# A change to a kernel

A Trainium2 kernel in Tile for eight cores. Each change is traced through the code before it is run; then its result is given, and at the end why.

## The inputs

From the reference program:

~~~python
D_MODEL = 2048
BATCH = 1
SEQ = 512
DEPTH = 1
HEAD_DIM = 128
N_HEADS_A = D_MODEL // 256
N_KV_A = max(1, N_HEADS_A // 4)
N_HEADS_B = D_MODEL // 256
GRID_W = 64
NA_ROWS = 8
NA_COLS = 16
Q_BLOCK = 128
ROPE_THETA = 10000.0
ROPE_AXIS_DIM = HEAD_DIM // 2
D_FF = -(-(8 * D_MODEL) // (3 * 256)) * 256
NORM_EPS = 1e-6
IN_SPLITS = (
    N_HEADS_A * HEAD_DIM,
    N_KV_A * HEAD_DIM,
    N_KV_A * HEAD_DIM,
    N_HEADS_B * HEAD_DIM,
    N_HEADS_B * HEAD_DIM,
    N_HEADS_B * HEAD_DIM,
    D_MODEL,
    D_MODEL,
)
D_IN = sum(IN_SPLITS)
kernel_name = "hybrid_gqa_natten_gated_encoder_block"
_drawn_inputs = setup_float32
def setup_float32(seed: int = 0) -> dict:
    key = jax.random.key(0)
    ks = jax.random.split(key, 20)
    f32 = jnp.float32
    D = D_MODEL
    def w(k, shape, fan_in):
        return jax.random.normal(k, shape, f32) * (fan_in ** -0.5)
    def gain(k, shape):
        return 1.0 + 0.05 * jax.random.normal(k, shape, f32)
    return {
        "x": jax.random.normal(ks[0], (BATCH, SEQ, D), f32),
        "c": jax.random.normal(ks[1], (BATCH, D), f32),
        "w_ada": w(ks[2], (DEPTH, D, 6 * D), D) * 0.5,
        "b_ada": 0.02 * jax.random.normal(ks[3], (DEPTH, 6 * D), f32),
        "norm1_w": gain(ks[4], (DEPTH, D)),
        "w_in": w(ks[5], (DEPTH, D, D_IN), D),
        "q_norm_w": gain(ks[6], (DEPTH, HEAD_DIM)),
        "k_norm_w": gain(ks[7], (DEPTH, HEAD_DIM)),
        "nat_rpb": 0.1 * jax.random.normal(ks[8], (DEPTH, N_HEADS_B, 2 * NA_ROWS - 1, 2 * NA_COLS - 1), f32),
        "w_oa": w(ks[9], (DEPTH, N_HEADS_A * HEAD_DIM, D), N_HEADS_A * HEAD_DIM),
        "w_ob": w(ks[10], (DEPTH, N_HEADS_B * HEAD_DIM, D), N_HEADS_B * HEAD_DIM),
        "w_out": w(ks[11], (DEPTH, D, D), D),
        "norm2_w": gain(ks[12], (DEPTH, D)),
        "w_ffn_gate": w(ks[13], (DEPTH, D, D_FF), D),
        "w_ffn_up": w(ks[14], (DEPTH, D, D_FF), D),
        "w_ffn_down": w(ks[15], (DEPTH, D_FF, D), D_FF),
        "final_w": gain(ks[16], (D,)),
    }
def setup_float32(seed=0):
    import zlib
    import numpy as np
    out = dict(_drawn_inputs(seed))
    spreads = {}
    factors = {'b_ada': 3.074,
     'norm1_w': 8.0,
     'q_norm_w': 8.0,
     'k_norm_w': 8.0,
     'nat_rpb': 8.0,
     'norm2_w': 3.782}
    for name, (base, spread) in spreads.items():
        noise = np.random.default_rng([zlib.crc32(name.encode()), seed]).standard_normal(out[name].shape)
        drawn = base * np.exp(spread * noise) if base else spread * noise
        out[name] = __import__('jax').numpy.asarray(drawn.astype(out[name].dtype))
    for name, factor in factors.items():
        out[name] = (out[name] * factor).astype(out[name].dtype)
    return out
def setup_inputs():
    return {k: jnp.asarray(v).astype(jnp.bfloat16) for k, v in setup_float32(0).items()}
~~~

## The kernel

This version passes the check below. Parts that the changes do not touch are left out, as marked.

~~~python
import numpy as np
import ml_dtypes
import concourse.bass as bass
from concourse import mybir
ALL8 = ("core_a", "core_b", "hbm")
BF = mybir.dt.bfloat16
HF = mybir.dt.float16
F32 = mybir.dt.float32
AF = mybir.ActivationFunctionType
OP = mybir.AluOpType
AX = mybir.AxisListType
EPS = 1e-6
NEG = -1e30
def input_shard_spec():
    return {
        "x": (None, None, ALL8),
        "norm1_w": (None, ALL8),
        "norm2_w": (None, ALL8),
        "final_w": (ALL8,),
        "nat_rpb": (None, ALL8, None, None),
        "w_oa": (None, None, ALL8),
        "w_ob": (None, None, ALL8),
# ... lines 23 to 27 left out
def _tables():
    tp = np.arange(512)
    col, row = tp // 8, tp % 8
    inv = 10000.0 ** (-np.arange(0, 64, 2, dtype=np.float64) / 64)
    ang = np.concatenate([row[:, None] * inv[None], col[:, None] * inv[None]], axis=-1)
    cs = np.stack([np.cos(ang), np.sin(ang)], 0).astype(np.float32)
    cs = cs.reshape(2, 4, 128, 64).transpose(2, 0, 1, 3).copy()
    perm = np.zeros((128, 128), np.float32)
    for i in range(16):
        for r in range(8):
            perm[(15 - i) * 8 + r, i * 8 + r] = 1.0
    shift = np.zeros((128, 128), np.float32)
    for i in range(64):
        shift[64 + i, i] = 1.0
    mask = np.full((128, 896), NEG, np.float32)
    for blk, (o, kc0, n) in {0: (0, 0, 32), 1: (256, 0, 48), 3: (640, 32, 32)}.items():
        for i in range(16):
            c = 16 * blk + i
            lo = min(max(c - 8, 0), 48)
            for j in range(n):
                if lo <= kc0 + j < lo + 16:
                    for r in range(8):
                        mask[(15 - i) * 8 + r, o + j * 8:o + j * 8 + 8] = 0.0
    cb = np.concatenate([np.eye(128), perm, shift, mask], axis=1).astype(ml_dtypes.bfloat16)
    return cs, cb
def kernel(tc, ins, outs):
    nc = tc.nc
    G = [list(range(8))]
    cs_np, cb_np = _tables()
    cs_d = nc.inline_tensor(cs_np, name="cs_tab")
    cb_d = nc.inline_tensor(cb_np, name="cb_tab")
    idf_d = nc.inline_tensor(np.eye(128, dtype=np.float32), name="idf_tab")
    fl_np = np.zeros((2, 128, 2), np.float32)
    fl_np[0, :, 0] = 1.0
# ... lines 62 to 65 left out
    with (
# ... lines 67 to 69 left out
        tc.tile_pool(name="dr", bufs=1, space=bass.MemoryType.DRAM) as dp,
        tc.manual_schedule(engines={mybir.EngineType.PE, mybir.EngineType.SP, mybir.EngineType.DVE, mybir.EngineType.Activation, mybir.EngineType.Pool}),
    ):
        def mm_ps(name):
            return pp.tile([128, 512], F32, name=name, tag="mm", bufs=4)
        def tr_ps(name, dt=BF):
            return pp.tile([128, 1024], dt, name=name, tag="tr", bufs=2)
        def sm_ps(name):
            return pp.tile([128, 512], F32, name=name, tag="sm", bufs=2)
        def group(*dsts):
            cm = tc.collective(replica_groups=G, shared_outs=list(dsts), sems=len(dsts))
            return [cm, cm.__enter__(), 0]
        def send(g, dst, src):
            recv = g[1].sems[g[2]]
            g[2] += 1
            inc = g[1].remote_dma_broadcast_einops(dst, src, remote_sem=recv, repeat="R p f -> S p R f")
            g[1].wait_inc(recv, inc, acquire=[dst])
        def done(g):
            g[0].__exit__(None, None, None)
        def after(dma, src):
            tc.add_manual_dep(dma.ins, src.ins.name, mybir.DependencyInfo(mybir.DependencyClass.Sync, mybir.DependencyReason.DATA), reason="queue order")
        def rsqrt_mean(out_ap, in_ap, inv_n):
            nc.vector.tensor_scalar(out=in_ap, in0=in_ap, scalar1=inv_n, scalar2=EPS, op0=OP.mult, op1=OP.add)
            nc.gpsimd.tensor_tensor(out=out_ap, in0=in_ap, in1=mhalf[:, 0:in_ap.shape[1]], op=OP.pow)
        w_gu = big.tile([128, 16, 1408], BF, name="w_gu", offset=0)
        adaG = big.tile([128, 16, 256], BF, name="adaG", offset=45056)
        adaS = big.tile([128, 2, 16, 256], BF, name="adaS", offset=61440)
        w_oab = big.tile([128, 2, 8, 256], BF, name="w_oab", offset=77824)
        w_o = big.tile([128, 16, 256], BF, name="w_o", offset=86016)
        wG = big.tile([128, 2, 16, 256], BF, name="wG", offset=94208)
        ada1 = big.tile([128, 2, 16, 256], BF, name="ada1", offset=110592)
        wA = big.tile([128, 16, 384], BF, name="wA", offset=126976)
        hT = big.tile([128, 2, 8, 512], HF, name="hT", offset=139264)
        xn = big.tile([128, 4, 256], HF, name="xn", offset=155648)
        hs = [big.tile([128, 2, 256], HF, name=f"hs{h}", offset=157696 + 1024 * h) for h in range(2)]
        hq = big.tile([128, 16, 128], HF, name="hq", offset=166912)
        kvall = big.tile([128, 8, 256], HF, name="kvall", offset=171008)
        c_sb = pool.tile([128, 16], BF, name="c_sb")
        bnrow = pool.tile([1, 8, 256], BF, name="bnrow")
        cst = pool.tile([128, 1280], BF, name="cst")
        idf = pool.tile([128, 128], F32, name="idf")
        ident16 = pool.tile([128, 128], HF, name="ident16")
        cs = pool.tile([128, 2, 4, 64], F32, name="cs")
        wqk = pool.tile([128, 256], BF, name="wqk")
        fw = pool.tile([128, 256], BF, name="fw")
        xs = pool.tile([128, 4, 256], BF, name="xs")
        mhalf = pool.tile([128, 16], F32, name="mhalf")
        nc.vector.memset(mhalf[:], -0.5)
        ones = pool.tile([1, 128], BF, name="ones")
        nc.vector.memset(ones[:], 1.0)
        dummy = pool.tile([128, 1], F32, name="dummy")
        nc.scalar.activation(out=dummy[:], in_=mhalf[:, 0:1], func=AF.Square)
        rt = pool.tile([128, 15], BF, name="rt")
        nc.vector.memset(rt[:], 0.0)
        ident = cst[:, 0:128]
        permr = cst[:, 128:256]
        shift = cst[:, 256:384]
        mask = cst[:, 384:1280]
        xv = ins["x"][0].rearrange("(r c) d -> c r d", r=8)
        for b in range(4):
            (nc.sync if b % 2 == 0 else nc.scalar).dma_start(out=xs[:, b, :], in_=xv[16 * b:16 * b + 16])
# ... lines 131 to 133 left out
        pid = nc.sync.partition_id()
# ... lines 135 to 139 left out
        w_ada = ins["w_ada"][0].rearrange("(p a) n -> p a n", p=128)
        def ld_ada(dst, o):
            return nc.sync.dma_start(out=dst, in_=w_ada[:, :, bass.ds(pid * 256 + 2048 * o, 256)])
        ld_ada(ada1[:, 1], 0)
        ssq = pool.tile([128, 4], F32, name="ssq")
        sq_last = []
        for b in range(4):
            junk = pool.tile([128, 256], BF, name=f"junk{b}", tag="junk", bufs=2)
            sq_last.append(nc.scalar.activation(out=junk[:], in_=xs[:, b, :], func=AF.Square, accum_out=ssq[:, b:b + 1]))
        after(ld_ada(ada1[:, 0], 1), sq_last[3])
        nc.sync.dma_start(out=bnrow[:, 6, :], in_=ins["norm1_w"][:, :])
        nc.sync.dma_start(out=bnrow[:, 7, :], in_=ins["norm2_w"][:, :])
        nc.sync.dma_start(out=bnrow[:, 0:6, :], in_=ins["b_ada"][:, :].rearrange("o (j n) -> o j n", j=6)[:, :, bass.ds(pid * 256, 256)])
        ssqa = pool.tile([128, 8, 4], F32, name="ssqa")
        gA = group(ssqa[:], hT[:, 0], hT[:, 1], kvall[:])
        send(gA, ssqa[:], ssq[:])
        cact = pool.tile([128, 16], HF, name="cact")
        nc.scalar.activation(out=cact[:], in_=c_sb[:], func=AF.Silu)
        nc.scalar.activation(out=dummy[:], in_=mhalf[:, 0:1], func=AF.Sigmoid)
        ps_c = sm_ps("ps_c")
        for j in (0, 1, 3, 4, 5, 6, 7):
            for m in range(2):
                nc.tensor.matmul(ps_c[:, 2 * j + m:2 * j + m + 1], lhsT=bnrow[0:1, j, 128 * m:128 * m + 128], rhs=ones[0:1, 0:1], start=True, stop=True)
        bn = pool.tile([128, 8, 2], F32, name="bn")
        for a, e in ((0, 4), (6, 16)):
            nc.vector.tensor_copy(out=bn[:].rearrange("p j m -> p (j m)")[:, a:e], in_=ps_c[:, a:e])
        def modcol(name, w):
            ps = sm_ps(f"ps_{name}")
            for m in range(2):
                for k in range(16):
                    nc.tensor.matmul(ps[:, m:m + 1], lhsT=w[:, k, 128 * m:128 * m + 128], rhs=cact[:, k:k + 1], start=(k == 0), stop=(k == 15))
            return ps
        ms = pool.tile([128, 4], F32, name="ms")
        nc.vector.tensor_reduce(out=ms[:], in_=ssqa[:].rearrange("p r b -> p b r"), axis=AX.X, op=OP.add)
        rs1 = pool.tile([128, 4], F32, name="rs1")
        rsqrt_mean(rs1[:], ms[:], 1.0 / 2048)
        ps_s = modcol("sh1", ada1[:, 1])
        sh1 = pool.tile([128, 2], F32, name="sh1")
        nc.vector.tensor_tensor(out=sh1[:], in0=ps_s[:, 0:2], in1=bn[:, 0, :], op=OP.add)
# ... lines 179 to 187 left out
        ps = modcol("sc1", ada1[:, 0])
        A1 = pool.tile([128, 2], F32, name="A1")
# ... lines 190 to 199 left out
        def ld(dst, col, w, a0=0, a1=16):
            return nc.sync.dma_start(out=dst, in_=w_in[:, a0:a1, bass.ds(col, w)])
# ... lines 202 to 207 left out
        fl = pool.tile([128, 2], F32, name="fl")
# ... lines 209 to 213 left out
        Mt = dp.tile([8, 128, 8], BF, name="Mt")
        for r in range(8):
            nc.sync.dma_start(out=Mt[r], in_=rt[:, 7 - r:15 - r])
        bt = pool.tile([128, 384], BF, name="bt", tag="bt")
# ... lines 218 to 221 left out
        def h_rhs(h, k):
            return hT[:, h, k // 2, 256 * (k % 2):256 * (k % 2) + 256]
        def h_tok(b, k):
            o = 256 * (k % 2) + 128 * (b % 2)
            return hT[:, b // 2, k // 2, o:o + 128]
        sg = pool.tile([128, 2, 2, 512], BF, name="sg")
        def gate(g, h):
            for m in range(2):
                ps = mm_ps(f"ps_g{g}{h}{m}")
                for k in range(16):
                    nc.tensor.matmul(ps[:, 0:256], lhsT=wG[:, g, k, 128 * m:128 * m + 128], rhs=h_rhs(h, k), start=(k == 0), stop=(k == 15))
                nc.scalar.activation(out=sg[:, g, m, 256 * h:256 * h + 256], in_=ps[:, 0:256], func=AF.Sigmoid)
# ... lines 234 to 236 left out
        wB = big.tile([128, 16, 384], BF, name="wB", offset=110592)
# ... lines 238 to 243 left out
        csq = pool.tile([128, 2, 64], F32, name="csq")
        nc.vector.tensor_scalar(out=csq[:, 0], in0=cs[:, 0, bass.ds(qv, 1), :].rearrange("p o d -> p (o d)"), scalar1=fl[:, 0:1], scalar2=fl[:, 1:2], op0=OP.mult, op1=OP.add)
        nc.vector.tensor_scalar(out=csq[:, 1], in0=cs[:, 1, bass.ds(qv, 1), :].rearrange("p o d -> p (o d)"), scalar1=fl[:, 0:1], scalar2=None, op0=OP.mult)
        wq = pool.tile([128, 256], F32, name="wq")
        nc.vector.tensor_scalar(out=wq[:, 128:256], in0=wqk[:, 128:256], scalar1=fl[:, 0:1], scalar2=fl[:, 1:2], op0=OP.mult, op1=OP.add)
        nc.vector.tensor_scalar(out=wq[:, 0:128], in0=wqk[:, 0:128], scalar1=128.0 ** -0.5, scalar2=None, op0=OP.mult)
        ps = mm_ps("ps_kv")
        for k in range(16):
            nc.tensor.matmul(ps[:, 0:256], lhsT=hq[:, k, :], rhs=wA[:, k, 128:384], start=(k == 0), stop=(k == 15))
        kvs = pool.tile([128, 2, 64, 2], HF, name="kvs")
        sqk = pool.tile([128, 2], F32, name="sqk")
        for j in range(2):
            jk = pool.tile([128, 256], BF, name=f"jkk{j}", tag="junk", bufs=2)
            nc.scalar.activation(out=jk[:, 0:128], in_=ps[:, 128 * j:128 * j + 128], func=AF.Square, accum_out=sqk[:, j:j + 1])
        rqk = pool.tile([128, 2], F32, name="rqk")
        rsqrt_mean(rqk[:], sqk[:], 1.0 / 128)
        nc.vector.tensor_scalar(out=rqk[:], in0=rqk[:], scalar1=fl[:, 0:1], scalar2=fl[:, 1:2], op0=OP.mult, op1=OP.add)
        kn = big.tile([128, 2, 64, 2], F32, name="kn", offset=160768)
        k0 = big.tile([128, 2, 64, 2], F32, name="k0", offset=161792)
        k1 = big.tile([128, 2, 64, 2], F32, name="k1", offset=162816)
# ... lines 264 to 274 left out
        def nr1(ps_ap, name):
            sq = pool.tile([128, 1], F32, name=f"sq{name}", tag="sq", bufs=3)
            jk = pool.tile([128, 256], BF, name=f"jk{name}", tag="junk", bufs=2)
            nc.scalar.activation(out=jk[:, 0:128], in_=ps_ap, func=AF.Square, accum_out=sq[:])
            rq = pool.tile([128, 1], F32, name=f"rq{name}", tag="rq", bufs=3)
            rsqrt_mean(rq[:], sq[:], 1.0 / 128)
            return ps_ap, rq, name
        def nr2(st, w_ap, c_ap, s_ap):
            ps_ap, rq, name = st
            qn = big.tile([128, 64, 2], F32, name=f"qn{name}", tag="qn", bufs=2, offset=163840)
            nc.vector.scalar_tensor_tensor(out=qn[:].rearrange("p a t -> p (a t)"), in0=ps_ap, scalar=rq[:], in1=w_ap, op0=OP.mult, op1=OP.mult)
            t0 = big.tile([128, 64, 2], F32, name=f"t0{name}", tag="t0", bufs=2, offset=164864)
            t1 = big.tile([128, 64, 2], F32, name=f"t1{name}", tag="t1", bufs=2, offset=165888)
            qr = pool.tile([128, 64, 2], HF, name=f"qr{name}", tag="qr", bufs=5)
# ... lines 289 to 294 left out
        qT = pool.tile([128, 512], HF, name="qT")
        qr = []
        st = []
        def q2(b):
            qr.append(nr2(st[b], wq[:, 0:128], cs[:, 0, b, :], cs[:, 1, b, :]))
# ... lines 300 to 307 left out
        after(ld(wB[:, :, 256:384], pid * 128 + 1536 + 2048, 128), kv_last)
        nc.sync.dma_start(out=w_oab[:, 0], in_=ins["w_oa"][0].rearrange("(h p) n -> p h n", p=128))
        nc.sync.dma_start(out=w_oab[:, 1], in_=ins["w_ob"][0].rearrange("(h p) n -> p h n", p=128))
        ld_ada(adaS[:, 1], 4)
        nc.sync.dma_start(out=w_o[:], in_=ins["w_out"][0].rearrange("(k p) n -> p k n", p=128))
        ld_ada(adaG[:], 2)
        ld_ada(adaS[:, 0], 3)
        nc.scalar.activation(out=dummy[:], in_=mhalf[:, 0:1], func=AF.Exp)
        BM = big.tile([128, 896], BF, name="BM", offset=53248)
        nc.vector.tensor_tensor(out=BM[:, 0:256], in0=bt[:, 128:384], in1=mask[:, 0:256], op=OP.add)
        nc.vector.tensor_tensor(out=BM[:, 256:640], in0=bt[:], in1=mask[:, 256:640], op=OP.add)
        nc.vector.tensor_tensor(out=BM[:, 640:896], in0=bt[:, 0:256], in1=mask[:, 640:896], op=OP.add)
        qkB = pool.tile([128, 2, 512], HF, name="qkB")
        vB = pool.tile([128, 4, 128], BF, name="vB")
        psb = {}
        def projB(j, h):
            if h == 0:
                psb[j] = mm_ps(f"ps_b{j}")
            ps = psb[j]
            for k in range(16):
                nc.tensor.matmul(ps[:, 256 * h:256 * h + 256], lhsT=wB[:, k, 128 * j:128 * j + 128], rhs=h_rhs(h, k), start=(k == 0), stop=(k == 15))
            nc.scalar.mul(out=qkB[:, j, 256 * h:256 * h + 256], in_=ps[:, 256 * h:256 * h + 256], mul=(128.0 ** -0.5 if j == 0 else 1.0))
        P = {}
        def softmax(ps, w, name):
            nm = pool.tile([128, 1], F32, name=f"nm{name}", tag="nm", bufs=4)
            nc.vector.tensor_reduce(out=nm[:], in_=ps[:, 0:w], axis=AX.X, op=OP.max, negate=True)
            pe = big.tile([128, 512], BF, name=f"pe{name}", tag="pe", bufs=4, offset=156672)
            sm = pool.tile([128, 1], F32, name=f"sm{name}", tag="smx", bufs=4)
            nc.scalar.activation(out=pe[:, 0:w], in_=ps[:, 0:w], func=AF.Exp, bias=nm[:], accum_out=sm[:])
            P[name] = (pe, sm, w)
        def softmax2(name):
            pe, sm, w = P[name]
            ri = pool.tile([128, 1], F32, name=f"ri{name}", tag="ri", bufs=4)
            nc.vector.reciprocal(ri[:], sm[:])
            nc.vector.tensor_scalar(out=pe[:, 0:w], in0=pe[:, 0:w], scalar1=ri[:], scalar2=None, op0=OP.mult)
        KB = [(0, 256, 0), (0, 384, 256), (128, 384, 256), (256, 256, 640)]
        KT = {"A": [[0, 1, 2, 3]] * 4, "B": [[0, 1], [0, 1, 2], [1, 2, 3], [2, 3]]}
        kT = pool.tile([128, 4, 128], HF, name="kT")
        vA = pool.tile([128, 4, 128], HF, name="vA")
        def SA(b):
            ps = mm_ps(f"ps_sa{b}")
            nc.tensor.matmul(ps[:], lhsT=qT[:, 128 * b:128 * b + 128], rhs=kT[:].rearrange("p q t -> p (q t)"), start=True, stop=True)
            softmax(ps, 512, f"A{b}")
        def SB(b):
            k0, w, o = KB[b]
            ps = mm_ps(f"ps_sb{b}")
            nc.tensor.matmul(ps[:, 0:w], lhsT=qkB[:, 0, 128 * b:128 * b + 128], rhs=qkB[:, 1, k0:k0 + w], start=True, stop=False)
            nc.tensor.matmul(ps[:, 0:w], lhsT=permr, rhs=BM[:, o:o + w], start=False, stop=True)
            softmax(ps, w, f"B{b}")
        PTs, psy = {}, {}
        def TP(hd, b):
            n = len(KT[hd][b])
            pt = tr_ps(f"pt_{hd}{b}")
            for i in range(n):
                nc.tensor.transpose(pt[:, 128 * i:128 * i + 128], P[f"{hd}{b}"][0][:, 128 * i:128 * i + 128], ident)
            PT = big.tile([128, 512], BF, name=f"PT{hd}{b}", tag="PT", bufs=3, offset=160768)
            nc.scalar.copy(out=PT[:, 0:128 * n], in_=pt[:, 0:128 * n])
            PTs[hd, b] = PT
        def PVm(hd, b):
            if b == 0:
                psy[hd] = sm_ps(f"ps_y{hd}")
            v = vA if hd == "A" else vB
            kt = KT[hd][b]
            for i, t in enumerate(kt):
                nc.tensor.matmul(psy[hd][:, 128 * b:128 * b + 128], lhsT=v[:, t, :], rhs=PTs[hd, b][:, 128 * i:128 * i + 128],
                                 start=(i == 0), stop=(i == len(kt) - 1))
        ps_v = []
        def VB(b):
            if b == 0:
                ps_v.append(sm_ps("ps_vb"))
            for k in range(16):
                nc.tensor.matmul(ps_v[0][:, 128 * b:128 * b + 128], lhsT=h_tok(b, k), rhs=wB[:, k, 256:384], start=(k == 0), stop=(k == 15))
            if b % 2 == 1:
                nc.scalar.copy(out=vB[:, b - 1:b + 1].rearrange("p b d -> p (b d)"), in_=ps_v[0][:, 128 * b - 128:128 * b + 128])
        yA = pool.tile([128, 512], BF, name="yA")
        yB = pool.tile([128, 512], BF, name="yB")
        yAall = big.tile([128, 8, 512], BF, name="yAall", offset=94208)
        yBall = big.tile([128, 8, 512], BF, name="yBall", offset=102400)
        mall = [big.tile([128, 8, 512], BF, name=f"mall{h}", offset=122880 + 8192 * h) for h in range(2)]
        gB = group(yAall[:], yBall[:], mall[0][:], mall[1][:])
        projB(0, 0)
        pt = tr_ps("pt_q", HF)
        for b in range(4):
            nc.tensor.transpose(pt[:, 128 * b:128 * b + 128], qr[b], ident16[:])
        nc.vector.tensor_copy(out=qT[:], in_=pt[:, 0:512])
        projB(0, 1)
        krv = big.tile([128, 4, 128], HF, name="krv", offset=55296)
# ... lines 395 to 428 left out
        zall = [big.tile([128, 8, 516], BF, name=f"zall{h}", offset=139264 + 8256 * h) for h in range(2)]
        wg_d = ins["w_ffn_gate"][0].rearrange("(k p) n -> p k n", p=128)
        wu_d = ins["w_ffn_up"][0].rearrange("(k p) n -> p k n", p=128)
        def ld_g(lo, hi):
            return nc.sync.dma_start(out=w_gu[:, :, lo:hi], in_=wg_d[:, :, lo:hi])
        def ld_u(lo, hi, o=768):
            return nc.sync.dma_start(out=w_gu[:, :, o + lo:o + hi], in_=wu_d[:, :, lo:hi])
        TP("B", 0)
# ... lines 437 to 441 left out
        A2 = pool.tile([128, 2], F32, name="A2")
        ps = modcol("sc2", adaS[:, 1])
# ... lines 444 to 457 left out
        tA = big.tile([128, 2, 512], BF, name="tA", offset=110592)
# ... lines 459 to 465 left out
        for h in range(2):
            mT = big.tile([128, 2, 256], BF, name=f"mT{h}", offset=112640 + 1024 * h)
            for m in range(2):
# ... lines 469 to 471 left out
                tB = big.tile([128, 256], BF, name=f"tB{h}{m}", tag="tBb", bufs=2, offset=114688)
# ... lines 473 to 479 left out
        g12 = pool.tile([128, 512], F32, name="g12")
# ... lines 481 to 484 left out
        nc.scalar.copy(out=g12[:, 0:256], in_=psg[:, 0:256])
        x1 = big.tile([128, 4, 256], F32, name="x1", offset=164864)
        zs = [big.tile([128, 2, 258], BF, name=f"zs{h}", offset=168960 + 1056 * h) for h in range(2)]
        pso, x1bs = {}, {}
        z_last = {}
        def O(b):
# ... lines 491 to 495 left out
            tt = pool.tile([128, 256], F32, name=f"tt{b}", tag="tB", bufs=2)
            nc.vector.tensor_tensor(out=tt[:], in0=ps[:, 0:256], in1=g12[:, 0:256], op=OP.mult)
            x1b = big.tile([128, 256], BF, name=f"x1b{b}", tag="x1b", bufs=2, offset=171072)
            nc.vector.tensor_tensor(out=x1b[:], in0=tt[:], in1=xs[:, b, :], op=OP.add)
            nc.vector.tensor_tensor(out=x1[:, b, :], in0=tt[:], in1=xs[:, b, :], op=OP.add)
            jk = pool.tile([128, 256], BF, name=f"jo{b}", tag="junk", bufs=2)
# ... lines 502 to 504 left out
        def ZT(b):
            h, bb = b // 2, b % 2
            pt = tr_ps(f"pt_z{b}")
            for m in range(2):
                nc.tensor.transpose(pt[:, 128 * m:128 * m + 128], x1bs[b][:, 128 * m:128 * m + 128], ident)
            nc.vector.tensor_scalar(out=zs[h][:, 0, 128 * bb:128 * bb + 128], in0=pt[:, 0:128], scalar1=A2[:, 0:1], scalar2=None, op0=OP.mult)
            z_last[b] = nc.scalar.activation(out=zs[h][:, 1, 128 * bb:128 * bb + 128], in_=pt[:, 128:256], func=AF.Copy, scale=A2[:, 1:2])
        r2ws = {}
        def RST(h):
            m2 = pool.tile([128, 2], F32, name=f"m2{h}")
            zv = zall[h][:].rearrange("p r (b c) -> p b r c", b=2)[:, :, :, 257]
            nc.vector.tensor_reduce(out=m2[:], in_=zv, axis=AX.X, op=OP.add)
            r2 = pool.tile([128, 2], F32, name=f"r2{h}")
            rsqrt_mean(r2[:], m2[:], 1.0 / 2048)
            r2w = big.tile([128, 2, 128], F32, name=f"r2w{h}", tag="r2w", offset=78336)
            nc.vector.tensor_copy(out=r2w[:], in_=r2[:].unsqueeze(2).to_broadcast([128, 2, 128]))
            r2ws[h] = (r2w, big.tile([128, 256], F32, name=f"rsb{h}", offset=79360 + 1024 * h))
        def RSB(h):
            r2w, rb = r2ws[h]
            ps_r = sm_ps(f"ps_r{h}")
            for bb in range(2):
                nc.tensor.matmul(ps_r[:, 128 * bb:128 * bb + 128], lhsT=r2w[:, bb, :], rhs=idf[:], start=True, stop=True)
            nc.vector.tensor_copy(out=rb[:], in_=ps_r[:, 0:256])
# ... lines 528 to 530 left out
        ps = modcol("sh2", adaS[:, 0])
# ... lines 532 to 542 left out
        bias = pool.tile([128, 11], F32, name="bias")
        hp_last = {}
        def gemm(h, n):
            ps = mm_ps(f"ps_f{h}{n}")
            w = 257 if h == 0 else 256
            for k in range(16):
                o = 258 * (k % 2)
                nc.tensor.matmul(ps[:, 0:w], lhsT=w_gu[:, k, 128 * n:128 * n + 128], rhs=zall[h][:, k // 2, o:o + w], start=(k == 0), stop=(k == 15))
            return ps
        def cbias(h, n, ps):
            if h == 0:
                nc.vector.tensor_copy(out=bias[:, n:n + 1], in_=ps[:, 256:257])
        pend = []
        def tail(h, hp):
            ps_s = sm_ps(f"ps_s{h}")
            ub, sl = pend.pop()
            nc.tensor.matmul(ps_s[:, 0:256], lhsT=shift, rhs=ub[:], start=True, stop=True)
            hp_last[h, 2] = nc.vector.tensor_tensor(out=hp[:, 1, :], in0=ps_s[:, 0:256], in1=sl[:], op=OP.mult)
        def FF(h, j, hp, mid=None):
            q = j % 2
            pg = gemm(h, j)
            if mid is not None:
                mid()
            if j == 0:
                if h == 0:
                    RST(0)
                pu = gemm(h, 6)
                RSB(h)
            rb = r2ws[h][1]
            tg = big.tile([128, 256], F32, name=f"tg{h}{j}", tag="tg", bufs=2, offset=71680)
            cbias(h, j, pg)
            nc.vector.tensor_tensor(out=tg[:], in0=pg[:, 0:256], in1=rb[:], op=OP.mult)
            sl = big.tile([128, 256], F32, name=f"sl{h}{j}", tag="sl", bufs=2, offset=73728)
            nc.scalar.activation(out=sl[:], in_=tg[:], func=AF.Silu, bias=bias[:, j:j + 1])
            if j < 5:
                if j:
                    pu = gemm(h, 6 + j)
                cbias(h, 6 + j, pu)
                tu = big.tile([128, 256], F32, name=f"tu{h}{j}", tag="tu", bufs=2, offset=75776)
                nc.vector.tensor_tensor(out=tu[:], in0=pu[:, 0:256], in1=rb[:], op=OP.mult)
                hp_last[h, j // 2] = nc.vector.scalar_tensor_tensor(out=hp[:, q, :], in0=tu[:], scalar=bias[:, 6 + j:7 + j], in1=sl[:], op0=OP.add, op1=OP.mult)
            else:
                ub = big.tile([128, 256], BF, name=f"ub{h}", tag="ub", offset=77824)
                nc.vector.tensor_scalar(out=ub[:], in0=tg[:], scalar1=bias[:, j:j + 1], scalar2=None, op0=OP.add)
                pend.append((ub, sl))
        adaG2 = big.tile([128, 16, 256], BF, name="adaG2", offset=86016)
        Gt = dp.tile([2, 128], F32, name="Gt")
        def g2row():
            ps = modcol("g2", adaG2)
            g2c = pool.tile([128, 2], F32, name="g2c")
            nc.vector.tensor_tensor(out=g2c[:], in0=ps[:, 0:2], in1=bn[:, 5, :], op=OP.add)
            with nc.allow_non_contiguous_dma("small"):
                nc.sync.dma_start(out=Gt[:].rearrange("m p -> p m"), in_=g2c[:])
            g_ap = Gt[:]
            nc.sync.dma_start(out=g12[:, 256:512], in_=bass.AP(tensor=g_ap.tensor, offset=g_ap.offset, ap=[[0, 128], [1, 256]]))
        def zt3():
            ZT(3)
            send(gZ, zall[1][:], zs[1][:].rearrange("p m t -> p (m t)"))
            done(gZ)
            after(ld_g(512, 704), z_last[3])
            ld_u(640, 704, 64)
            ld_ada(adaG2[:], 5)
        w_d = big.tile([128, 8, 5, 256], BF, name="w_d", offset=45056)
        w_dt = big.tile([128, 8, 256], BF, name="w_dt", offset=65536)
        nc.vector.memset(w_dt[64:128], 0.0)
        wd = ins["w_ffn_down"][0].rearrange("(r n) d -> n r d", r=8)
        def newhp(h, p):
            return big.tile([128, 2, 256], BF, name=f"hp{h}{p}", tag="hp", bufs=2, offset=69632)
        def sendhp(h, p, hp):
            send(gC, hid[h][p][:], hp[:].rearrange("p q t -> p (q t)"))
        def ld_d(j):
            return nc.sync.dma_start(out=w_d[:, :, j, :], in_=wd[128 * j:128 * j + 128])
        hp = newhp(0, 0)
        FF(0, 0, hp, zt3)
        hid = [[big.tile([128, 8, 512], BF, name=f"hid{h}{p}", offset=(94208 + 8192 * (3 * h + p) if 3 * h + p < 5 else 156672))
# ... lines 618 to 623 left out
        hp = newhp(0, 1)
# ... lines 625 to 634 left out
        g2row()
        after(ld_d(4), hp_last[0, 2])
        nc.sync.dma_start(out=w_dt[0:64], in_=wd[640:704])
        hp = newhp(1, 0)
# ... lines 639 to 641 left out
        hp = newhp(1, 1)
# ... lines 643 to 651 left out
        fas = [big.tile([128, 8, 257], BF, name=f"fa{b}", offset=4128 * b) for b in range(4)]
        gD = group(*[f[:] for f in fas])
        psd = {}
        def D(b):
            h, bb = b // 2, b % 2
            ps = mm_ps(f"ps_d{b}")
            n = 0
            for j in range(6):
                for r in range(8):
                    o = 256 * (j % 2) + 128 * bb
                    nc.tensor.matmul(ps[:, 0:256], lhsT=hid[h][j // 2][:, r, o:o + 128],
                                     rhs=(w_d[:, r, j, :] if j < 5 else w_dt[:, r, :]), start=(n == 0), stop=(n == 47))
                    n += 1
            psd[b] = ps
        def X(b):
            tt = pool.tile([128, 256], F32, name=f"td{b}", tag="tB", bufs=2)
            nc.vector.tensor_tensor(out=tt[:], in0=psd[b][:, 0:256], in1=g12[:, 256:512], op=OP.mult)
            nc.vector.tensor_tensor(out=tt[:], in0=tt[:], in1=x1[:, b, :], op=OP.add)
            fx = big.tile([128, 257], BF, name=f"fx{b}", tag="fx", bufs=2, offset=24832)
            jk = pool.tile([128, 256], BF, name=f"jf{b}", tag="junk", bufs=2)
            with nc.allow_low_precision(reason="engine sums in fp32; partial sums travel as bf16"):
                nc.scalar.activation(out=jk[:], in_=tt[:], func=AF.Square, accum_out=fx[:, 256:257])
            nc.vector.tensor_tensor(out=fx[:, 0:256], in0=tt[:], in1=fw[:], op=OP.mult)
            send(gD, fas[b][:], fx[:])
            if b == 3:
                done(gD)
        rfs = {}
        def FA(b):
            mf = pool.tile([128, 1], F32, name=f"mf{b}")
            nc.vector.tensor_reduce(out=mf[:], in_=fas[b][:, :, 256:257].rearrange("p r b -> p b r"), axis=AX.X, op=OP.add)
            rfs[b] = pool.tile([128, 1], F32, name=f"rf{b}")
            rsqrt_mean(rfs[b][:], mf[:], 1.0 / 2048)
        def FB(b):
            ot = big.tile([128, 8, 256], BF, name=f"ot{b}", tag="ot", bufs=4, offset=28672)
            nc.vector.tensor_scalar(out=ot[:, 0:5], in0=fas[b][:, 0:5, 0:256], scalar1=rfs[b][:], scalar2=None, op0=OP.mult)
            nc.scalar.activation(out=ot[:, 5:8], in_=fas[b][:, 5:8, 0:256], func=AF.Copy, scale=rfs[b][:])
            ov_b = ov[16 * b:16 * b + 16].rearrange("c r (e d) -> c r e d", e=8)
            nc.sync.dma_start(out=ov_b[:, :, 0:5], in_=ot[:, 0:5])
            nc.scalar.dma_start(out=ov_b[:, :, 5:8], in_=ot[:, 5:8])
        D(0)
        X(0)
        D(1)
        FA(0)
        X(1)
        FB(0)
        D(2)
        FA(1)
        X(2)
        FB(1)
        D(3)
        FA(2)
        X(3)
        FB(2)
        FA(3)
        FB(3)
~~~

## The check

Each version is built for the chip and then run in the instruction-level simulator with its race detector on. The run must end, and the outputs must be finite and agree with the reference within bounds. A version can fail by a data race, a semaphore race, a deadlock, NaN or inf, wrong values, a read of memory that it has not written, or a refusal by the build. The simulator fills memory that was never written with NaN and refuses most reads of bytes that still belong to an earlier tile. Tile gives a tile its slot at its first write; tiles of one tag take their slots in the order in which the code first writes them, while other ready work may be reordered; a deadlock over slots is found when the kernel is built. The race detector takes semaphore waits and drains, with what follows from them, as order. Queue order serves between TensorE's matmuls and transposes, except in the row-tile case below; on another engine it does not order a compute instruction's write after an earlier compute instruction's read, whatever the distance. It also counts as data races, when nothing orders them, two engines on one PSUM bank and 32-partition quadrant, reads included; two matmuls from different row tiles of one tiling mode into one bank and quadrant; and two Pool instructions in which different Q7 cores both read or both write the same 16 partitions, the cores being counted from each operand's start partition. A wait on an engine's compute instruction covers its earlier compute instructions. Most reads of SBUF or PSUM bytes last written under another tensor's name are refused, padding included.

## Change 1, to the kernel above

~~~diff
--- before.py
+++ after.py
@@ -36,9 +36,6 @@
     for i in range(16):
         for r in range(8):
             perm[(15 - i) * 8 + r, i * 8 + r] = 1.0
-    shift = np.zeros((128, 128), np.float32)
-    for i in range(64):
-        shift[64 + i, i] = 1.0
     mask = np.full((128, 896), NEG, np.float32)
     for blk, (o, kc0, n) in {0: (0, 0, 32), 1: (256, 0, 48), 3: (640, 32, 32)}.items():
         for i in range(16):
@@ -48,15 +45,22 @@
                 if lo <= kc0 + j < lo + 16:
                     for r in range(8):
                         mask[(15 - i) * 8 + r, o + j * 8:o + j * 8 + 8] = 0.0
-    cb = np.concatenate([np.eye(128), perm, shift, mask], axis=1).astype(ml_dtypes.bfloat16)
-    return cs, cb
+    cb = np.concatenate([np.eye(128), perm, mask], axis=1).astype(ml_dtypes.bfloat16)
+    mv = np.zeros((2, 128, 2, 128), np.float32)
+    for i in range(64):
+        mv[0, 64 + i, 0, i] = 1.0
+        mv[0, i, 1, i] = 1.0
+        mv[1, 64 + i, 0, 64 + i] = 1.0
+        mv[1, i, 1, 64 + i] = 1.0
+    return cs, cb, mv.astype(ml_dtypes.bfloat16)
 def kernel(tc, ins, outs):
     nc = tc.nc
     G = [list(range(8))]
-    cs_np, cb_np = _tables()
+    cs_np, cb_np, mv_np = _tables()
     cs_d = nc.inline_tensor(cs_np, name="cs_tab")
     cb_d = nc.inline_tensor(cb_np, name="cb_tab")
     idf_d = nc.inline_tensor(np.eye(128, dtype=np.float32), name="idf_tab")
+    mv_d = nc.inline_tensor(mv_np, name="mv_tab")
     fl_np = np.zeros((2, 128, 2), np.float32)
     fl_np[0, :, 0] = 1.0
     fl_np[1, :, 1] = 1.0
@@ -106,7 +110,7 @@
         kvall = big.tile([128, 8, 256], HF, name="kvall", offset=171008)
         c_sb = pool.tile([128, 16], BF, name="c_sb")
         bnrow = pool.tile([1, 8, 256], BF, name="bnrow")
-        cst = pool.tile([128, 1280], BF, name="cst")
+        cst = pool.tile([128, 1152], BF, name="cst")
         idf = pool.tile([128, 128], F32, name="idf")
         ident16 = pool.tile([128, 128], HF, name="ident16")
         cs = pool.tile([128, 2, 4, 64], F32, name="cs")
@@ -123,14 +127,15 @@
         nc.vector.memset(rt[:], 0.0)
         ident = cst[:, 0:128]
         permr = cst[:, 128:256]
-        shift = cst[:, 256:384]
-        mask = cst[:, 384:1280]
+        mask = cst[:, 256:1152]
         xv = ins["x"][0].rearrange("(r c) d -> c r d", r=8)
         for b in range(4):
             (nc.sync if b % 2 == 0 else nc.scalar).dma_start(out=xs[:, b, :], in_=xv[16 * b:16 * b + 16])
         with nc.allow_non_contiguous_dma("small"):
             nc.scalar.dma_start(out=c_sb[:], in_=ins["c"][0].rearrange("(p a) -> p a", p=128))
         nc.scalar.dma_start(out=ident16[:], in_=idh_d[:, :])
+        nc.scalar.dma_start(out=bnrow[:, 6, :], in_=ins["norm1_w"][:, :])
+        nc.scalar.dma_start(out=bnrow[:, 7, :], in_=ins["norm2_w"][:, :])
         pid = nc.sync.partition_id()
         pv_ = nc.vector.partition_id()
         kvv = pv_ // 4
@@ -141,28 +146,19 @@
         def ld_ada(dst, o):
             return nc.sync.dma_start(out=dst, in_=w_ada[:, :, bass.ds(pid * 256 + 2048 * o, 256)])
         ld_ada(ada1[:, 1], 0)
+        nc.sync.dma_start(out=bnrow[:, 0:6, :], in_=ins["b_ada"][:, :].rearrange("o (j n) -> o j n", j=6)[:, :, bass.ds(pid * 256, 256)])
         ssq = pool.tile([128, 4], F32, name="ssq")
         sq_last = []
         for b in range(4):
             junk = pool.tile([128, 256], BF, name=f"junk{b}", tag="junk", bufs=2)
             sq_last.append(nc.scalar.activation(out=junk[:], in_=xs[:, b, :], func=AF.Square, accum_out=ssq[:, b:b + 1]))
         after(ld_ada(ada1[:, 0], 1), sq_last[3])
-        nc.sync.dma_start(out=bnrow[:, 6, :], in_=ins["norm1_w"][:, :])
-        nc.sync.dma_start(out=bnrow[:, 7, :], in_=ins["norm2_w"][:, :])
-        nc.sync.dma_start(out=bnrow[:, 0:6, :], in_=ins["b_ada"][:, :].rearrange("o (j n) -> o j n", j=6)[:, :, bass.ds(pid * 256, 256)])
         ssqa = pool.tile([128, 8, 4], F32, name="ssqa")
         gA = group(ssqa[:], hT[:, 0], hT[:, 1], kvall[:])
         send(gA, ssqa[:], ssq[:])
         cact = pool.tile([128, 16], HF, name="cact")
         nc.scalar.activation(out=cact[:], in_=c_sb[:], func=AF.Silu)
         nc.scalar.activation(out=dummy[:], in_=mhalf[:, 0:1], func=AF.Sigmoid)
-        ps_c = sm_ps("ps_c")
-        for j in (0, 1, 3, 4, 5, 6, 7):
-            for m in range(2):
-                nc.tensor.matmul(ps_c[:, 2 * j + m:2 * j + m + 1], lhsT=bnrow[0:1, j, 128 * m:128 * m + 128], rhs=ones[0:1, 0:1], start=True, stop=True)
-        bn = pool.tile([128, 8, 2], F32, name="bn")
-        for a, e in ((0, 4), (6, 16)):
-            nc.vector.tensor_copy(out=bn[:].rearrange("p j m -> p (j m)")[:, a:e], in_=ps_c[:, a:e])
         def modcol(name, w):
             ps = sm_ps(f"ps_{name}")
             for m in range(2):
@@ -174,8 +170,6 @@
         rs1 = pool.tile([128, 4], F32, name="rs1")
         rsqrt_mean(rs1[:], ms[:], 1.0 / 2048)
         ps_s = modcol("sh1", ada1[:, 1])
-        sh1 = pool.tile([128, 2], F32, name="sh1")
-        nc.vector.tensor_tensor(out=sh1[:], in0=ps_s[:, 0:2], in1=bn[:, 0, :], op=OP.add)
         ptx = []
         for b in range(4):
             nc.vector.tensor_scalar(out=xn[:, b, :], in0=xs[:, b, :], scalar1=rs1[:, b:b + 1], scalar2=None, op0=OP.mult)
@@ -185,6 +179,15 @@
                 for b in range(2):
                     nc.tensor.transpose(pt[:, 256 * m + 128 * b:256 * m + 128 * b + 128], xn[:, 2 * h + b, 128 * m:128 * m + 128], ident16[:])
             ptx.append(pt)
+        ps_c = sm_ps("ps_c")
+        for j in (0, 1, 3, 4, 5, 6, 7):
+            for m in range(2):
+                nc.tensor.matmul(ps_c[:, 2 * j + m:2 * j + m + 1], lhsT=bnrow[0:1, j, 128 * m:128 * m + 128], rhs=ones[0:1, 0:1], start=True, stop=True)
+        bn = pool.tile([128, 8, 2], F32, name="bn")
+        for a, e in ((0, 4), (6, 16)):
+            nc.vector.tensor_copy(out=bn[:].rearrange("p j m -> p (j m)")[:, a:e], in_=ps_c[:, a:e])
+        sh1 = pool.tile([128, 2], F32, name="sh1")
+        nc.vector.tensor_tensor(out=sh1[:], in0=ps_s[:, 0:2], in1=bn[:, 0, :], op=OP.add)
         ps = modcol("sc1", ada1[:, 0])
         A1 = pool.tile([128, 2], F32, name="A1")
         nc.vector.tensor_tensor(out=A1[:], in0=ps[:, 0:2], in1=bn[:, 1, :], op=OP.add)
@@ -307,11 +310,13 @@
         q2(3)
         after(ld(wB[:, :, 256:384], pid * 128 + 1536 + 2048, 128), kv_last)
         nc.sync.dma_start(out=w_oab[:, 0], in_=ins["w_oa"][0].rearrange("(h p) n -> p h n", p=128))
-        nc.sync.dma_start(out=w_oab[:, 1], in_=ins["w_ob"][0].rearrange("(h p) n -> p h n", p=128))
-        ld_ada(adaS[:, 1], 4)
-        nc.sync.dma_start(out=w_o[:], in_=ins["w_out"][0].rearrange("(k p) n -> p k n", p=128))
-        ld_ada(adaG[:], 2)
-        ld_ada(adaS[:, 0], 3)
+        c0 = nc.sync.dma_start(out=w_oab[:, 1], in_=ins["w_ob"][0].rearrange("(h p) n -> p h n", p=128))
+        c1 = ld_ada(adaS[:, 1], 4)
+        c2 = nc.sync.dma_start(out=w_o[:], in_=ins["w_out"][0].rearrange("(k p) n -> p k n", p=128))
+        after(c2, c0)
+        c3 = ld_ada(adaG[:], 2)
+        after(c3, c1)
+        after(ld_ada(adaS[:, 0], 3), c2)
         nc.scalar.activation(out=dummy[:], in_=mhalf[:, 0:1], func=AF.Exp)
         BM = big.tile([128, 896], BF, name="BM", offset=53248)
         nc.vector.tensor_tensor(out=BM[:, 0:256], in0=bt[:, 128:384], in1=mask[:, 0:256], op=OP.add)
@@ -386,11 +391,11 @@
         mall = [big.tile([128, 8, 512], BF, name=f"mall{h}", offset=122880 + 8192 * h) for h in range(2)]
         gB = group(yAall[:], yBall[:], mall[0][:], mall[1][:])
         projB(0, 0)
+        projB(0, 1)
         pt = tr_ps("pt_q", HF)
         for b in range(4):
             nc.tensor.transpose(pt[:, 128 * b:128 * b + 128], qr[b], ident16[:])
         nc.vector.tensor_copy(out=qT[:], in_=pt[:, 0:512])
-        projB(0, 1)
         krv = big.tile([128, 4, 128], HF, name="krv", offset=55296)
         nc.vector.tensor_copy(out=krv[:], in_=kvall[:, 0:4, bass.ds(kvv * 128, 128)])
         nc.vector.tensor_copy(out=vA[:], in_=kvall[:, 4:8, bass.ds(kvv * 128, 128)])
@@ -556,23 +561,29 @@
         def tail(h, hp):
             ps_s = sm_ps(f"ps_s{h}")
             ub, sl = pend.pop()
-            nc.tensor.matmul(ps_s[:, 0:256], lhsT=shift, rhs=ub[:], start=True, stop=True)
-            hp_last[h, 2] = nc.vector.tensor_tensor(out=hp[:, 1, :], in0=ps_s[:, 0:256], in1=sl[:], op=OP.mult)
+            nc.tensor.matmul(ps_s[:, 0:256], lhsT=mv[:, 0, :], rhs=ub[:], start=True, stop=True)
+            nc.tensor.matmul(ps_s[:, 256:512], lhsT=mv[:, 1, :], rhs=sl[:], start=True, stop=True)
+            s2 = big.tile([128, 256], F32, name=f"s2{h}", tag="s2", offset=81920)
+            nc.scalar.copy(out=s2[:], in_=ps_s[:, 256:512])
+            hp_last[h, 2] = nc.vector.tensor_tensor(out=hp[:, 1, :], in0=ps_s[:, 0:256], in1=s2[:], op=OP.mult)
         def FF(h, j, hp, mid=None):
             q = j % 2
+            if h == 0 and j == 0:
+                RST(0)
             pg = gemm(h, j)
             if mid is not None:
                 mid()
             if j == 0:
-                if h == 0:
-                    RST(0)
                 pu = gemm(h, 6)
                 RSB(h)
             rb = r2ws[h][1]
             tg = big.tile([128, 256], F32, name=f"tg{h}{j}", tag="tg", bufs=2, offset=71680)
             cbias(h, j, pg)
             nc.vector.tensor_tensor(out=tg[:], in0=pg[:, 0:256], in1=rb[:], op=OP.mult)
-            sl = big.tile([128, 256], F32, name=f"sl{h}{j}", tag="sl", bufs=2, offset=73728)
+            if j < 5:
+                sl = big.tile([128, 256], F32, name=f"sl{h}{j}", tag="sl", bufs=2, offset=73728)
+            else:
+                sl = big.tile([128, 256], BF, name=f"sb{h}", tag="sb", offset=81408)
             nc.scalar.activation(out=sl[:], in_=tg[:], func=AF.Silu, bias=bias[:, j:j + 1])
             if j < 5:
                 if j:
@@ -595,17 +606,19 @@
                 nc.sync.dma_start(out=Gt[:].rearrange("m p -> p m"), in_=g2c[:])
             g_ap = Gt[:]
             nc.sync.dma_start(out=g12[:, 256:512], in_=bass.AP(tensor=g_ap.tensor, offset=g_ap.offset, ap=[[0, 128], [1, 256]]))
+        w_d = big.tile([128, 8, 5, 256], BF, name="w_d", offset=45056)
+        w_dt = big.tile([128, 4, 256], BF, name="w_dt", offset=65536)
+        mv = big.tile([128, 2, 128], BF, name="mv", offset=67584)
+        wd = ins["w_ffn_down"][0].rearrange("(r n) d -> n r d", r=8)
         def zt3():
             ZT(3)
             send(gZ, zall[1][:], zs[1][:].rearrange("p m t -> p (m t)"))
             done(gZ)
             after(ld_g(512, 704), z_last[3])
             ld_u(640, 704, 64)
+            par = pid % 2
+            nc.sync.dma_start(out=mv[:], in_=mv_d[bass.ds(par, 1), :, :, :].rearrange("o p s c -> (o p) s c"))
             ld_ada(adaG2[:], 5)
-        w_d = big.tile([128, 8, 5, 256], BF, name="w_d", offset=45056)
-        w_dt = big.tile([128, 8, 256], BF, name="w_dt", offset=65536)
-        nc.vector.memset(w_dt[64:128], 0.0)
-        wd = ins["w_ffn_down"][0].rearrange("(r n) d -> n r d", r=8)
         def newhp(h, p):
             return big.tile([128, 2, 256], BF, name=f"hp{h}{p}", tag="hp", bufs=2, offset=69632)
         def sendhp(h, p, hp):
@@ -634,11 +647,19 @@
         sendhp(0, 2, hp2)
         g2row()
         after(ld_d(4), hp_last[0, 2])
-        nc.sync.dma_start(out=w_dt[0:64], in_=wd[640:704])
+        wd2 = ins["w_ffn_down"][0].rearrange("(i u n) d -> u n i d", u=2, n=704)
+        for u in range(2):
+            nc.sync.dma_start(out=w_dt[64 * u:64 * u + 64], in_=wd2[u, 640:704])
         hp = newhp(1, 0)
         FF(1, 0, hp)
         FF(1, 1, hp)
         sendhp(1, 0, hp)
+        tsum = [None, None]
+        def TS(h):
+            tsum[h] = big.tile([128, 4, 256], BF, name=f"tsum{h}", offset=168960 + 2112 * h)
+            v = hid[h][2][:].rearrange("p (i u) (j t) -> p i u j t", u=2, j=2)
+            nc.vector.tensor_tensor(out=tsum[h][:], in0=v[:, :, 0, 1, :], in1=v[:, :, 1, 1, :], op=OP.add)
+        TS(0)
         hp = newhp(1, 1)
         FF(1, 2, hp)
         FF(1, 3, hp)
@@ -649,58 +670,84 @@
         sendhp(1, 2, hp3)
         done(gC)
         ov = out[0].rearrange("(r c) d -> c r d", r=8)
-        fas = [big.tile([128, 8, 257], BF, name=f"fa{b}", offset=4128 * b) for b in range(4)]
-        gD = group(*[f[:] for f in fas])
         psd = {}
-        def D(b):
+        def D(b, c0=0, c1=256):
             h, bb = b // 2, b % 2
-            ps = mm_ps(f"ps_d{b}")
+            ps = mm_ps(f"ps_d{b}{c0}")
             n = 0
-            for j in range(6):
+            for j in range(5):
                 for r in range(8):
                     o = 256 * (j % 2) + 128 * bb
-                    nc.tensor.matmul(ps[:, 0:256], lhsT=hid[h][j // 2][:, r, o:o + 128],
-                                     rhs=(w_d[:, r, j, :] if j < 5 else w_dt[:, r, :]), start=(n == 0), stop=(n == 47))
+                    nc.tensor.matmul(ps[:, 0:c1 - c0], lhsT=hid[h][j // 2][:, r, o:o + 128], rhs=w_d[:, r, j, c0:c1], start=(n == 0), stop=False)
                     n += 1
-            psd[b] = ps
-        def X(b):
-            tt = pool.tile([128, 256], F32, name=f"td{b}", tag="tB", bufs=2)
-            nc.vector.tensor_tensor(out=tt[:], in0=psd[b][:, 0:256], in1=g12[:, 256:512], op=OP.mult)
-            nc.vector.tensor_tensor(out=tt[:], in0=tt[:], in1=x1[:, b, :], op=OP.add)
-            fx = big.tile([128, 257], BF, name=f"fx{b}", tag="fx", bufs=2, offset=24832)
-            jk = pool.tile([128, 256], BF, name=f"jf{b}", tag="junk", bufs=2)
-            with nc.allow_low_precision(reason="engine sums in fp32; partial sums travel as bf16"):
-                nc.scalar.activation(out=jk[:], in_=tt[:], func=AF.Square, accum_out=fx[:, 256:257])
-            nc.vector.tensor_tensor(out=fx[:, 0:256], in0=tt[:], in1=fw[:], op=OP.mult)
-            send(gD, fas[b][:], fx[:])
-            if b == 3:
-                done(gD)
+            for i in range(4):
+                nc.tensor.matmul(ps[:, 0:c1 - c0], lhsT=tsum[h][:, i, 128 * bb:128 * bb + 128], rhs=w_dt[:, i, c0:c1], start=False, stop=(i == 3))
+            psd[b, c0] = ps
+        fsq = pool.tile([128, 4, 2], F32, name="fsq")
+        def X(b, c0=0, c1=256, i=0):
+            w = c1 - c0
+            tt = pool.tile([128, 256], F32, name=f"td{b}{c0}", tag="tB", bufs=2)
+            nc.vector.tensor_tensor(out=tt[:, 0:w], in0=psd[b, c0][:, 0:w], in1=g12[:, 256 + c0:256 + c1], op=OP.mult)
+            nc.vector.tensor_tensor(out=tt[:, 0:w], in0=tt[:, 0:w], in1=x1[:, b, c0:c1], op=OP.add)
+            fx = big.tile([128, 256], BF, name=f"fx{b}{c0}", tag="fx", bufs=3, offset=24832)
+            jk = pool.tile([128, 256], BF, name=f"jf{b}{c0}", tag="junk", bufs=2)
+            nc.scalar.activation(out=jk[:, 0:w], in_=tt[:, 0:w], func=AF.Square, accum_out=fsq[:, b, i:i + 1])
+            nc.vector.tensor_tensor(out=fx[:, 0:w], in0=tt[:, 0:w], in1=fw[:, c0:c1], op=OP.mult)
+            return fx
+        eps_t = pool.tile([128, 1], F32, name="eps_t")
+        nc.vector.memset(eps_t[:], EPS)
         rfs = {}
-        def FA(b):
-            mf = pool.tile([128, 1], F32, name=f"mf{b}")
-            nc.vector.tensor_reduce(out=mf[:], in_=fas[b][:, :, 256:257].rearrange("p r b -> p b r"), axis=AX.X, op=OP.add)
+        def FA(b, n=1):
+            mf = pool.tile([128, 2], F32, name=f"mf{b}")
+            nc.vector.tensor_reduce(out=mf[:, 0:1], in_=fqa[b][:], axis=AX.XY, op=OP.add)
+            nc.scalar.activation(out=mf[:, 1:2], in_=mf[:, 0:1], func=AF.Sqrt, scale=1.0 / 2048, bias=eps_t[:])
             rfs[b] = pool.tile([128, 1], F32, name=f"rf{b}")
-            rsqrt_mean(rfs[b][:], mf[:], 1.0 / 2048)
-        def FB(b):
+            nc.vector.reciprocal(rfs[b][:], mf[:, 1:2])
+        def FB(b, srcs):
             ot = big.tile([128, 8, 256], BF, name=f"ot{b}", tag="ot", bufs=4, offset=28672)
-            nc.vector.tensor_scalar(out=ot[:, 0:5], in0=fas[b][:, 0:5, 0:256], scalar1=rfs[b][:], scalar2=None, op0=OP.mult)
-            nc.scalar.activation(out=ot[:, 5:8], in_=fas[b][:, 5:8, 0:256], func=AF.Copy, scale=rfs[b][:])
+            for s, lo, hi, r0, r1, eng in srcs:
+                if eng == 0:
+                    nc.vector.tensor_scalar(out=ot[:, r0:r1, lo:hi], in0=s[:, r0:r1, :], scalar1=rfs[b][:], scalar2=None, op0=OP.mult)
+                else:
+                    nc.scalar.activation(out=ot[:, r0:r1, lo:hi], in_=s[:, r0:r1, :], func=AF.Copy, scale=rfs[b][:])
             ov_b = ov[16 * b:16 * b + 16].rearrange("c r (e d) -> c r e d", e=8)
             nc.sync.dma_start(out=ov_b[:, :, 0:5], in_=ot[:, 0:5])
             nc.scalar.dma_start(out=ov_b[:, :, 5:8], in_=ot[:, 5:8])
+        fas = [big.tile([128, 8, 256], BF, name=f"fa{b}", offset=4096 * b) for b in range(3)]
+        fa3 = [big.tile([128, 8, 128], BF, name=f"fa3{i}", offset=12288 + 2048 * i) for i in range(2)]
+        fqa = [big.tile([128, 8, 2 if b == 3 else 1], F32, name=f"fqa{b}", offset=16384 + 64 * b) for b in range(4)]
+        gD = group(*([f[:] for f in fas] + [f[:] for f in fa3] + [f[:] for f in fqa]))
+        def FS(b):
+            return [(fas[b], 0, 256, 0, 5, 0), (fas[b], 0, 256, 5, 8, 1)]
+        def send_pair(b, fx):
+            send(gD, fqa[b][:], fsq[:, b, 0:1])
+            send(gD, fas[b][:], fx[:])
+        def send_half(i, fx):
+            send(gD, fa3[i][:], fx[:, 0:128])
         D(0)
-        X(0)
+        nc.scalar.activation(out=dummy[:], in_=mhalf[:, 0:1], func=AF.Sqrt, scale=-1.0)
+        fx = X(0)
+        send_pair(0, fx)
+        TS(1)
         D(1)
         FA(0)
-        X(1)
-        FB(0)
+        fx = X(1)
+        send_pair(1, fx)
+        FB(0, FS(0))
         D(2)
         FA(1)
-        X(2)
-        FB(1)
-        D(3)
+        fx = X(2)
+        send_pair(2, fx)
+        FB(1, FS(1))
+        D(3, 0, 128)
+        fxa = X(3, 0, 128, 0)
+        send_half(0, fxa)
+        D(3, 128, 256)
         FA(2)
-        X(3)
-        FB(2)
+        fxb = X(3, 128, 256, 1)
+        send(gD, fqa[3][:], fsq[:, 3, :])
+        send_half(1, fxb)
+        done(gD)
+        FB(2, FS(2))
         FA(3)
-        FB(3)
+        FB(3, [(fa3[0], 0, 128, 0, 5, 0), (fa3[0], 0, 128, 5, 8, 1), (fa3[1], 128, 256, 0, 5, 0), (fa3[1], 128, 256, 5, 8, 1)])
~~~

### Trace

1. Hunks in order.
 - `_tables`: `shift` removed, `mv` (2,128,2,128) added, `mask` moves to columns 256:1152 of `cst`.
 - Norm gains load on the scalar queue; `b_ada` loads earlier.
 - `ps_c`, `bn`, `sh1` move behind the first transposes (tag `sm`).
 - `c0`..`c3`: weight loads chained by `after`.
 - `projB(0, 1)` moves before `pt_q`.
 - `tail`: two matmuls into `ps_s`, new `s2`; `sl` becomes bf16 for j = 5. `RST(0)` moves before the first gemm.
 - `w_dt` shrinks to [128,4,256]; `mv` at 67584; the memset is removed.
 - `TS`, `tsum`; `D` in column ranges; `X` with `fsq`; `FA` with Sqrt; `gD` with nine destinations.

2. Constants. 128+128+896 = 1152, equal to the new `cst` width. The load of `cst` is left out, so its form is not judged.

3. Does moving `ps_c` tangle the two `sm` slots? First writes are now `ps_sh1`, `ps_c`, `ps_sc1`. The third needs the slot of `ps_c`, released by the `bn` copies. These wait for `ps_c`, already ahead of `ps_sc1` on TensorE. The vector queue before them holds the `xn` work, fed by `rs1`. There is no cycle. All `bnrow` rows except the unused bias `j` = 2 and 5 are read after their loads; row 2 and 5 are loaded too.

4. `after(c2, c0)`, `after(c3, c1)` and the last on `c2` point backwards along one queue, so they only delay. `projB(0, 1)` writes columns 256:512 of a bank whose columns 0:256 ScalarE reads. Tile orders two engines on one bank of one tensor, and k = 0 has `start=True`, which clears bits and not data. Closed.

5. `RST(0)` early: can VectorE block on `zall[0]` while a peer needs it? The first gemm reads `zall[0]` ahead of `mid()` already, so its send precedes `FF(0, 0)`. `zt3` sends only `zall[1]`. Each peer's first send needs nothing from `RST(0)`, so the wait ends. `r2w` is written before `RSB(0)` reads it.

6. Tail algebra. `gemm(h, 5)` covers columns 640:768: gate tail on partitions 0..63, up tail on 64..127, since `ld_u(640, 704, 64)` fills 704:768. Even core: `mv[0, 64+i, 0, i]` puts up row 64+i on row i, and `mv[0, i, 1, i]` puts gate row i on row i; rows 64..127 are zero. Odd core: both land on 64+i, rows 0..63 zero. All 128 rows of `hp[:, 1, :]` are written.

7. Tail PSUM: do ScalarE and VectorE meet in the bank of `ps_s`? VectorE reads `in1=s2[:]`, which ScalarE writes from `ps_s[:, 256:512]`, so its read follows. The second `start=True` clears bits over the bank but leaves the finished columns 0:256 intact, as the Trainium skill's PSUM page says of `first_mm`. Both matmul operands are bf16.

8. Bytes. `ub` 77824..78336, `r2w` to 79360, `rsb0/1` to 81408, `sb` 81408..81920, `s2` 81920..82944, `adaG2` from 86016. All but `adaG2` lie in old `w_oab`, whose projections precede. `w_dt` 65536..67584, `mv` 67584..68096, `hp` from 69632. These cover `adaS[:, 0]`, last read by `modcol("sh2", ...)`, coded before `zt3`; overlap tracking makes the load wait for it. `mv` is loaded in `zt3`, ahead of either tail.

9. Is all of `w_dt` written without the memset? u = 0 and 1 fill partitions 0:64 and 64:128 with [64,4,256]. D_FF = 5632 = 4*2*704, so `wd2[u, 640:704]` at i is row (2i+u)*704+640.., the tail of rank 2i+u. It matches step 6 when `par = pid % 2` and slot r is rank r, as `w_ada` at `pid * 256` beside the split of `x` implies.

10. `TS(h)`: (i u) = 8, (j t) = 512; `v[:, :, u, 1, :]` is columns 256:512 of slot 2i+u, [128,4,256]. Adding zeros is exact. `tsum0` is 168960..171008 over `zs0` and most of `zs1`; `tsum1` 171072..173120 over `x1b`. Could `TS(0)` overwrite `zs1` during its send? It is coded after the send, and the send is a tracked reader. `hid[0][2]` is sent by `sendhp(0, 2, hp2)` on every core before this vector wait. `TS(1)` follows `done(gC)` and precedes `D(2)`.

11. `D`: 40 matmuls, start only at n = 0, then four with stop at i = 3. Tag `mm` has four slots and five `ps_d` tiles; the fifth follows the reads in `X(0)`. `X(3, 0, 128, 0)` and `X(3, 128, 256, 1)` use matching slices of `x1`, `g12`, `fw`. `fx` has three slots, 24832..26368, below `ot` at 28672; the fourth waits for the first send.

12. `gD`: 3+2+4 = 9 destinations; sends are 2+2+2+1+1+1 = 9, one semaphore each. Offsets: `fas` to 12288, `fa3` to 16384, `fqa` to 16640. All lie in `w_gu`, finished before the group's outputs are free. Is an unwritten `fsq` sent? b < 3 sends `0:1`, b = 3 sends both after both Squares. The [128,1] fp32 source is the oddest operand; its innermost step is 1, and `ssq` travels the same call at [128,4]. The Trainium skill does not say of a smallest remote size.

13. `FA`: the sum over eight ranks (and two halves) into fp32 `mf[:, 0:1]`, Sqrt with 1/2048 and `eps_t`, then reciprocal: the same norm. The dummy Sqrt sees -1 * -0.5 = 0.5, so no NaN. Dropping `allow_low_precision` agrees with `fsq` being fp32. Queue loops: reduce (DVE), Sqrt (ACT), reciprocal (DVE); ACT ahead holds the preceding Square, which needs only earlier vector work. `FA(2)` before the last `X` waits on peers' `X(2)`, which no later step gates.

14. `FB(3)`: `fa3[0]` to columns 0:128, `fa3[1]` to 128:256, ranks split 5 and 3; every byte of `ot` is written before its two stores.

15. Weighing. No certain fault was found. The riskiest new access is the `tsum0` write over `zs1`, closed by the send being a tracked reader; next are the 4-byte sends, closed by `fqa` and `fsq` shapes matching. The forecast is that the version passes, with leftover doubt over the left-out lines and builder checks on the tiny sends.

Verdict before the run: it passes the check (chance of passing: 77 in 100).

### Result

The version passed the check.

## Why change 1 passed

A near version deadlocked:

~~~text
concourse.bass_interp.DeadlockException: Deadlock detected!
Tile s20_1580 (needed by I-1581, InstTensorCopy from kernel.py::567) is waiting for a slot of tag 's2' of pool 'big' (bufs=1); live tiles on the bytes of that tag's free slots: r2w1_1528.
Tile ps_r1_1686 (needed by I-1687, InstMatmult from kernel.py::531) is waiting for a slot of tag 'sm' of pool 'ps' (bufs=2); all of that tag's slots are held by ps_g2_1611, ps_s0_1577.
If the tiles on a line above must be live at the same time, raise bufs= for their tag or give some of them another tag.
If tiles on the same bytes must be live at the same time, give one of them other bytes, for example with offset= or a larger ring window.
[cut]
~~~

From that version to this one:

~~~diff
--- before.py
+++ after.py
@@ -564,5 +564,5 @@
             nc.tensor.matmul(ps_s[:, 0:256], lhsT=mv[:, 0, :], rhs=ub[:], start=True, stop=True)
             nc.tensor.matmul(ps_s[:, 256:512], lhsT=mv[:, 1, :], rhs=sl[:], start=True, stop=True)
-            s2 = big.tile([128, 256], F32, name=f"s2{h}", tag="s2", offset=78336)
+            s2 = big.tile([128, 256], F32, name=f"s2{h}", tag="s2", offset=81920)
             nc.scalar.copy(out=s2[:], in_=ps_s[:, 256:512])
             hp_last[h, 2] = nc.vector.tensor_tensor(out=hp[:, 1, :], in0=ps_s[:, 0:256], in1=s2[:], op=OP.mult)
@@ -726,5 +726,5 @@
             send(gD, fa3[i][:], fx[:, 0:128])
         D(0)
-        nc.scalar.activation(out=dummy[:], in_=mhalf[:, 0:1], func=AF.Sqrt)
+        nc.scalar.activation(out=dummy[:], in_=mhalf[:, 0:1], func=AF.Sqrt, scale=-1.0)
         fx = X(0)
         send_pair(0, fx)
~~~

The likeliest place to break was the new `s2` in `tail`. It is written while `ps_s` still holds one of the two `sm` PSUM slots.

In the near version `s2` sat at offset 78336. Its 1024 bytes are exactly those of `r2w`: `[128, 2, 128]` in F32, tag `r2w`, 78336..79360.

The message closes a ring there:
- `s20` waits for the live `r2w1`.
- `r2w1` is released after the matmuls of `RSB(1)`, whose output `ps_r1` waits for an `sm` slot.
- Those slots are held by `ps_s0` and `ps_g2`.
- `ps_s0` is not free until `nc.scalar.copy(out=s2[:], in_=ps_s[:, 256:512])` has run, which is the instruction waiting for `s20`.
- `ps_g2` is read by a vector op coded after `tail(0)`, likely held behind the product that reads `s2`.

The numbers in the tile names place `r2w1` (1528) before `s20` (1580). The `RST(1)` call itself is left out.

In this version `offset=81920` puts `s2` at 81920..82944, above `sb` (81408..81920) and below `adaG2` (86016). So the copy needs no `r2w` release, and `ps_s0` can drain. The other line that differs, `scale=-1.0`, touches no slot: it only turns the dummy Sqrt's argument from -0.5 into 0.5. The rule comes from the message: a tile waits for live tiles on its bytes, other tags included. Tile found this while building, so nothing would reach a chip.

The trace in hindsight. The forecast was right, and step 8 decided it: its byte list, recounted, keeps `s2` off `r2w`. It never followed the two `sm` slots through `tail`, `g2row` and `RSB(1)`, so it showed disjoint bytes without seeing which cycle they prevent.

Step 3 is false in "the unused bias `j` = 2 and 5": the loop `(0, 1, 3, 4, 5, 6, 7)` reads row 5, and `g2row` uses `bn[:, 5, :]`; it skips row 2 alone. Step 8 is false in counting `hp` among the tiles over `adaS[:, 0]`: that half ends at 69632, where `hp` begins, so `hp` lies over `adaS[:, 1]`, read by `modcol("sc2", ...)`.

Step 15 named `tsum0` over `zs1` as riskiest; the near run points to `s2`.

The pass settles the doubt on the 4-byte sends for the build and the simulator. Steps 2, 3 and 5 leaned on left-out lines (the `cst` load, code around the transposes, the `zall[0]` send).

To carry over. When a new tile at a fixed offset must be written before a PSUM slot can be freed, list the live tiles on its bytes and check that none of them needs that same PSUM tag for its last read.
